# A change to a kernel

A Trainium2 kernel in Tile for eight cores. Each change is traced through the code before it is run; then its result is given, and at the end why.

## The inputs

From the reference program:

~~~python
D_MODEL = 1024
BATCH = 1
SEQ = 1024
DEPTH = 1
GLA_HEADS = 4
GLA_V = D_MODEL // 2
GLA_DV = GLA_V // GLA_HEADS
GLA_DK = GLA_DV // 2
GLA_QK = GLA_HEADS * GLA_DK
GLA_GATE_RANK = 16
GLA_GATE_NORMALIZER = 16.0
HGRN_HEADS = 4
HGRN_V = D_MODEL - GLA_V
HGRN_DV = HGRN_V // HGRN_HEADS
HGRN_DK = 128
HGRN_K = HGRN_HEADS * HGRN_DK
MIX_WIDTH = GLA_V + HGRN_V
CHUNK = 64
D_FF = 4 * D_MODEL
N_MOD = 6
EPS = 1e-6
IN_SPLITS = (GLA_QK, GLA_QK, GLA_V, GLA_GATE_RANK, GLA_V,
             HGRN_K, HGRN_K, HGRN_V, HGRN_V)
IN_WIDTH = sum(IN_SPLITS)
IN_OFFSETS = [int(o) for o in np.cumsum(IN_SPLITS)[:-1]]
kernel_name = "hymba_style_gla_hgrn2_adaln_layer"
_drawn_inputs = setup_float32
def setup_float32(seed: int = 0) -> dict:
    key = jax.random.key(0)
    ks = jax.random.split(key, 14)
    nrm = jax.random.normal
    f32 = jnp.float32
    return {
        "x": nrm(ks[0], (BATCH, SEQ, D_MODEL), f32),
        "c": nrm(ks[1], (BATCH, D_MODEL), f32),
        "w_ada": nrm(ks[2], (DEPTH, D_MODEL, N_MOD * D_MODEL), f32) * (D_MODEL ** -0.5),
        "b_ada": nrm(ks[3], (DEPTH, N_MOD * D_MODEL), f32) * 0.02,
        "w_in": nrm(ks[4], (DEPTH, D_MODEL, IN_WIDTH), f32) * (D_MODEL ** -0.5),
        "gla_gate_w2": nrm(ks[5], (DEPTH, GLA_GATE_RANK, GLA_QK), f32) * (GLA_GATE_RANK ** -0.5),
        "gla_gate_b2": nrm(ks[6], (DEPTH, GLA_QK), f32) * 0.02,
        "gla_norm_g": 1.0 + 0.02 * nrm(ks[7], (DEPTH, GLA_DV), f32),
        "hgrn_lb_logits": nrm(ks[8], (DEPTH + 1, HGRN_K), f32) * 0.1,
        "hgrn_norm_g": 1.0 + 0.02 * nrm(ks[9], (DEPTH, HGRN_DV), f32),
        "w_out": nrm(ks[10], (DEPTH, MIX_WIDTH, D_MODEL), f32) * (MIX_WIDTH ** -0.5),
        "w_mlp1": nrm(ks[11], (DEPTH, D_MODEL, D_FF), f32) * (D_MODEL ** -0.5),
        "w_mlp2": nrm(ks[12], (DEPTH, D_FF, D_MODEL), f32) * (D_FF ** -0.5),
        "final_norm_g": 1.0 + 0.02 * nrm(ks[13], (D_MODEL,), f32),
    }
def setup_float32(seed=0):
    import zlib
    import numpy as np
    out = dict(_drawn_inputs(seed))
    spreads = {}
    factors = {'gla_gate_b2': 8.0,
     'gla_norm_g': 8.0,
     'hgrn_lb_logits': 8.0,
     'hgrn_norm_g': 8.0,
     'final_norm_g': 2.838}
    for name, (base, spread) in spreads.items():
        noise = np.random.default_rng([zlib.crc32(name.encode()), seed]).standard_normal(out[name].shape)
        drawn = base * np.exp(spread * noise) if base else spread * noise
        out[name] = __import__('jax').numpy.asarray(drawn.astype(out[name].dtype))
    for name, factor in factors.items():
        out[name] = (out[name] * factor).astype(out[name].dtype)
    return out
def setup_inputs():
    return {k: jnp.asarray(v).astype(jnp.bfloat16) for k, v in setup_float32(0).items()}
~~~

## The kernel

This version passes the check below.

~~~python
import ml_dtypes
import numpy as np
import concourse.bass as bass
import concourse.tile as tile
from concourse import mybir
from concourse.expressions import smax, smin
from concourse.libnrt import get_dma_mask_from_physical, logical_to_physical_core_id
from concourse.replica_groups import PhysicalAddress
from contextlib import ExitStack
F32 = mybir.dt.float32
BF16 = mybir.dt.bfloat16
ACT = mybir.ActivationFunctionType
ALU = mybir.AluOpType
AX = mybir.AxisListType
ENG = mybir.EngineType
ALL = ("core_a", "core_b", "hbm")
GROUPS = [list(range(8))]
EPS = 1e-6
def input_shard_spec():
    return {
        "c": (None, ALL),
        "w_ada": (None, ALL, None),
    }
def _core_table():
    tab = np.zeros((8, 128, 8), np.float32)
    for r in range(8):
        h = float(r >= 4)
        g = 1.0 - h
        tab[r, :, 0] = h
        tab[r, :, 1] = g
        tab[r, :, 3] = -h
        tab[r, :, 4] = np.log(1.0 if h else 0.25)
        tab[r, :, 6] = 1.0 if h else 1.0 / 16.0
        tab[r, :, 7] = -tab[r, :, 6]
    return tab
def kernel(tc, ins, outs):
    nc = tc.nc
    out = outs[0]
    x, c, w_ada, b_ada = ins["x"], ins["c"], ins["w_ada"], ins["b_ada"]
    w_in, w2g, b2g = ins["w_in"], ins["gla_gate_w2"], ins["gla_gate_b2"]
    w_out, w_m1, w_m2 = ins["w_out"], ins["w_mlp1"], ins["w_mlp2"]
    core_tab = nc.inline_tensor(_core_table(), name="core_tab")
    mask_np = np.zeros((128, 64), np.float32)
    for s in range(128):
        mask_np[s, s % 64:] = 1.0
    cst_np = np.concatenate([np.eye(128, dtype=np.float32), mask_np], axis=1).astype(ml_dtypes.bfloat16)
    cst_d = nc.inline_tensor(cst_np, name="cst")
    pid = nc.partition_id(engines=[ENG.SP, ENG.Activation, ENG.Pool])
    mx = smax(pid - 4, 0)
    g = smin(smax(pid - 3, 0), 1)
    hd = pid - g * 4
    odd = pid % 2
    def at(v, hi):
        return nc.s_assert_within(v, 0, hi)
    with ExitStack() as st:
        per = st.enter_context(tc.tile_pool(name="per", bufs=1))
        psA = st.enter_context(tc.tile_pool(name="psA", bufs=1, space=bass.MemoryType.PSUM))
        early = per
        def bank(nm, tag, dt=F32):
            return psA.tile([128, 512 if dt == F32 else 1024], dt, name=nm, tag=tag)
        def ptile(sh, dt, nm, **kw):
            return per.tile(list(sh), dt, name=nm, **kw)
        mg0 = ptile([128, 8, 16], F32, "mg0")
        mg1 = ptile([128, 8, 32], F32, "mg1")
        mT = [ptile([128, 8, 64], BF16, f"mT{h}") for h in range(2)]
        h2x = [ptile([128, 2, 8, 64], BF16, f"h2x{h}") for h in range(2)]
        prx = [ptile([128, 8, 64], F32, f"prx{h}") for h in range(2)]
        xT = [[ptile([128, 8, 4, 64], BF16, f"xT{h}{b}") for b in range(2)] for h in range(2)]
        every = [ptile([128, 8, 512], BF16, f"every{h}") for h in range(2)]
        ones = ptile([128, 128], BF16, "ones")
        nc.vector.memset(ones[:], 1.0)
        nc.vector.memset(every[0][:], 0.0)
        nc.vector.memset(every[1][:, 0:2, :], 0.0)
        ms = ExitStack()
        ms.enter_context(tc.manual_schedule(engines={ENG.PE, ENG.Activation, ENG.DVE, ENG.SP, ENG.Pool}))
        tab = ptile([128, 8], F32, "tab")
        nc.gpsimd.dma_start(out=tab[:], in_=core_tab[bass.ds(pid, 1), :, :].rearrange("o p f -> (o p) f"))
        w2t = ptile([128, 128], BF16, "w2t")
        lrT = ptile([128, 8, 128], BF16, "lrT")
        b2t = ptile([1, 128], BF16, "b2t")
        nc.gpsimd.memset(w2t[:], 0.0)
        nc.gpsimd.memset(b2t[:], 0.0)
        nc.gpsimd.memset(lrT[:], 0.0)
        nc.gpsimd.dma_start(out=w2t[0:16, 0:64], in_=w2g[0, :, bass.ds(at(hd * 64, 192), 64)])
        nc.gpsimd.dma_start(out=b2t[:, 0:64], in_=b2g[:, bass.ds(at(hd * 64, 192), 64)])
        bada_t = ptile([48, 128], BF16, "bada_t")
        nc.gpsimd.dma_start(out=bada_t[:], in_=b_ada[0, :].rearrange("(j p) -> j p", p=128))
        cx = ExitStack()
        cc = cx.enter_context(tc.collective(
            replica_groups=GROUPS, shared_outs=[mg0[:], mg1[:], mT[0][:], mT[1][:], *(t[:] for p in xT for t in p),
                                               *(t[:, 1] for t in h2x), *(t[:] for t in prx), *(e[:] for e in every)], sems=14))
        big = []
        def after(i, j, why):
            tc.add_manual_dep(
                i.ins, j.ins.name,
                mybir.DependencyInfo(mybir.DependencyClass.Sync, mybir.DependencyReason.DATA), reason=why)
        def load(dst, src, depth=3):
            i = nc.sync.dma_start(out=dst, in_=src)
            big.append(i)
            if len(big) > depth:
                after(i, big[-1 - depth], "limit the loads in flight")
            return i
        def wcols(off, n):
            return w_in[0, :, bass.ds(at(off, 3600 - n), n)].rearrange("(k p) f -> p k f", p=128)
        xo = ptile([128, 1024], BF16, "xo")
        nc.sync.dma_start(out=xo[0:64, :], in_=x[0, bass.ds(at(pid * 64, 448), 64), :])
        nc.scalar.dma_start(out=xo[64:128, :], in_=x[0, bass.ds(at(pid * 64 + 512, 960), 64), :])
        c_t = ptile([128, 1], BF16, "c_t")
        nc.sync.dma_start(out=c_t[:], in_=c[0, :].rearrange("(p o) -> p o", o=1))
        wa0 = ptile([128, 2048], BF16, "wa0", tag="wa0")
        cst = ptile([128, 192], BF16, "cst")
        nc.sync.dma_start(out=cst[:], in_=cst_d[:, :])
        ident, mask = cst[:, 0:128], cst[:, 128:192]
        wlr = ptile([128, 8, 16], BF16, "wlr")
        nc.sync.dma_start(out=wlr[:], in_=w_in[0, :, 1024:1040].rearrange("(k p) f -> p k f", p=128))
        nc.sync.dma_start(out=wa0[:], in_=w_ada[0, :, 0:2048])
        wz = ptile([128, 8, 128], BF16, "wz")
        wq = ptile([128, 8, 128], BF16, "wq")
        wv = ptile([128, 8, 128], BF16, "wv")
        wg = ptile([128, 8, 128], BF16, "wg")
        nc.sync.dma_start(out=wz[:], in_=wcols(pid * 128 + 1552, 128))
        lbl = ptile([128, 2], BF16, "lbl")
        ng = ptile([128, 2], BF16, "ng")
        for i in range(2):
            nc.sync.dma_start(
                out=lbl[:, i:i + 1],
                in_=ins["hgrn_lb_logits"][i, bass.ds(at(hd * 128, 384), 128)].rearrange("(p o) -> p o", o=1))
        nc.sync.dma_start(out=ng[:, 0:1], in_=ins["gla_norm_g"][0, :].rearrange("(p o) -> p o", o=1))
        nc.sync.dma_start(out=ng[:, 1:2], in_=ins["hgrn_norm_g"][0, :].rearrange("(p o) -> p o", o=1))
        flagH, flagG = tab[:, 0:1], tab[:, 1:2]
        ones1 = ptile([1, 512], BF16, "ones1")
        nc.vector.memset(ones1[:], 1.0)
        epsc = ptile([128, 1], F32, "epsc")
        nc.vector.memset(epsc[:], EPS)
        scz = []
        for h in range(2):
            z = ptile([128, 4, 128], BF16, f"scz{h}")
            nc.vector.memset(z[:], 0.0)
            scz.append(z)
        nc.scalar.preload_act_table_set("natural_log_exp_and_others")
        xs = ptile([128, 2], F32, "xs")
        sj = ptile([128, 1024], BF16, "sj")
        ct = ptile([128, 1], F32, "ct")
        nc.scalar.activation(sj[:, 0:512], xo[:, 0:512], ACT.Square, accum_out=xs[:, 0:1])
        nc.vector.scalar_tensor_tensor(sj[:, 512:], xo[:, 512:], 1.0, xo[:, 512:], ALU.mult, ALU.mult, accum_out=xs[:, 1:2])
        xr = ptile([128, 1], F32, "xr")
        nc.vector.tensor_tensor(xr[:], xs[:, 0:1], xs[:, 1:2], ALU.add)
        nc.scalar.activation(ct[:], c_t[:], ACT.Exp, scale=-1.0)
        nc.vector.tensor_scalar(ct[:], ct[:], 1.0, None, op0=ALU.add)
        nc.vector.reciprocal(ct[:], ct[:])
        cs = ptile([128, 1], BF16, "cs")
        nc.vector.tensor_tensor(cs[:], c_t[:], ct[:], ALU.mult)
        nc.scalar.activation(xr[:], xr[:], ACT.Ln, scale=1.0 / 1024, bias=epsc[:])
        nc.scalar.activation(xr[:], xr[:], ACT.Exp, scale=-0.5)
        xn = ptile([128, 1024], BF16, "xn")
        nc.vector.tensor_scalar(xn[:], xo[:], xr[:], None, op0=ALU.mult)
        def dummies(n):
            wm = bank(f"wm{len(warmed)}", "p2")
            warmed.append(n)
            for i in range(n):
                nc.tensor.matmul(wm[:, 0:128], ones[:], ones[:], start=True, stop=True)
        warmed = []
        dummies(40)
        pslr = bank("pslr", "p3", BF16)
        plv = pslr[:].rearrange("p (k c) -> p k c", k=8)
        for k in range(8):
            nc.tensor.transpose(plv[0:16, k, :], wlr[:, k, :], ident)
        nc.scalar.copy(lrT[0:16], plv[0:16])
        dummies(4)
        pst = bank("pst", "p0", BF16)
        ptv = pst[:].rearrange("p (k c) -> p k c", k=8)
        for k in range(8):
            nc.tensor.transpose(ptv[:, k, :], xn[:, k * 128:(k + 1) * 128], ident)
        xnT = [ptile([128, 8, 64], BF16, f"xnT{h}") for h in range(2)]
        nc.vector.tensor_copy(xnT[0][:], ptv[:, :, 0:64])
        psm = bank("psm", "p4")
        for j in range(16):
            nc.tensor.matmul(psm[:, j:j + 1], wa0[:, j * 128:(j + 1) * 128], cs[:], start=True, stop=True)
        mp0 = ptile([128, 16], F32, "mp0")
        mp_i = nc.vector.tensor_copy(mp0[:], psm[:, 0:16])
        nc.vector.tensor_scalar(w2t[:], w2t[:], flagG, None, op0=ALU.mult)
        inc = cc.remote_dma_broadcast_einops(mg0[:], mp0[:], remote_sem=cc.sems[0], repeat="R p f -> S p R f")
        cc.wait_inc(cc.sems[0], inc, acquire=[mg0[:]])
        def x_send(h):
            for b in range(2):
                inc = cc.remote_dma_broadcast_einops(
                    xT[h][b][:].rearrange("p r k c -> p r (k c)"), xnT[h][:, b * 4:b * 4 + 4, :].rearrange("p k c -> p (k c)"),
                    remote_sem=cc.sems[4 + 2 * h + b], repeat="R p f -> S p R f")
                cc.wait_inc(cc.sems[4 + 2 * h + b], inc, acquire=[xT[h][b][:]])
        x_send(0)
        psb = bank("psb", "p5", BF16)
        nc.tensor.transpose(psb[:, 0:48], bada_t[:], ident[0:48, 0:48])
        bad = ptile([128, 48], F32, "bad")
        nc.vector.tensor_copy(bad[:], psb[:, 0:48])
        identH = ptile([128, 128], BF16, "identH")
        nc.vector.tensor_scalar(identH[:], ident, flagH, None, op0=ALU.mult)
        dummies(3)
        wze = ptile([128, 8, 128], BF16, "wze")
        for hh in range(2):
            psz = bank(f"psz{hh}", f"p{6 + hh}")
            dummies(2 * hh)
            pzv = psz[:].rearrange("p (k c) -> p k c", k=4)
            for k in range(4):
                nc.tensor.matmul(pzv[:, k, :], lrT[:, hh * 4 + k, :], w2t[:], start=(k == 0), stop=False)
            nc.tensor.matmul(psz[:], identH[:], wz[:, hh * 4:hh * 4 + 4, :].rearrange("p k c -> p (k c)"), start=False, stop=True)
            nc.scalar.copy(wze[:, hh * 4:hh * 4 + 4, :], pzv)
        mod0 = ptile([128, 16], F32, "mod0")
        nc.vector.tensor_reduce(mod0[:], mg0[:].rearrange("p r j -> p j r"), axis=AX.X, op=ALU.add)
        nc.vector.tensor_tensor(mod0[:], mod0[:], bad[:, 0:16], ALU.add)
        m_i = nc.vector.tensor_scalar(mod0[:, 8:16], mod0[:, 8:16], 1.0, None, op0=ALU.add)
        xoT = ptile([128, 8, 128], BF16, "xoT")
        pso = bank("pso", "p1", BF16)
        pov = pso[:].rearrange("p (k c) -> p k c", k=8)
        for k in range(8):
            nc.tensor.transpose(pov[:, k, :], xo[:, k * 128:(k + 1) * 128], ident)
        dummies(2)
        nc.vector.tensor_scalar(b2t[:], b2t[:], tab[0:1, 1:2], None, op0=ALU.mult)
        def wqcols(off):
            return wcols(pid * 64 + mx * 64 + off, 64)
        i_ld = load(wq[:, :, 0:64], wqcols(g * 1296), depth=9)
        after(i_ld, mp_i, "behind the gather")
        load(wq[:, :, 64:128], wqcols(g * 1104 + 256), depth=9)
        load(wv[:], wcols(pid * 128 + g * 1552 + 512, 128), depth=9)
        i_wg = load(wg[:], wcols(pid * 128 + g * 1536 + 1040, 128), depth=9)
        grow = ptile([128, 512], BF16, "grow")
        for b in range(2):
            nc.sync.dma_start(
                out=grow[b * 64:(b + 1) * 64, :],
                in_=ins["final_norm_g"][b * 512:(b + 1) * 512].rearrange("(o f) -> o f", o=1).to_broadcast([64, 512]))
        wa1 = []
        for i in range(2):
            t = ptile([128, 2048], BF16, f"wa1_{i}")
            load(t[:], w_ada[0, :, 2048 + i * 2048:4096 + i * 2048])
            wa1.append(t)
        wo = [ptile([128, 4, 1024], BF16, f"wo{i}", tag=f"wo{i}") for i in range(2)]
        for i in range(4):
            load(wo[i // 2][:, (i % 2) * 2:(i % 2) * 2 + 2, :], w_out[0, i * 256:(i + 1) * 256, :].rearrange("(k p) f -> p k f", p=128))
        xm = [[ptile([128, 4, 512], BF16, f"xm{h}{b}") for b in range(2)] for h in range(2)]
        def x_mod(h, b, on_pool=()):
            for i in range(4):
                k = b * 4 + i
                d = xm[h][b][:, i, :].rearrange("p (r c) -> p r c", r=8)
                if i == 3:
                    nc.scalar.activation(d, xT[h][b][:, :, i, :], ACT.Identity, scale=mod0[:, 8 + k:9 + k], bias=mod0[:, k:k + 1])
                else:
                    eng = nc.gpsimd if i in on_pool else nc.vector
                    eng.tensor_scalar(d, xT[h][b][:, :, i, :], mod0[:, 8 + k:9 + k], mod0[:, k:k + 1], op0=ALU.mult, op1=ALU.add)
        k4 = ptile([128, 8], F32, "k4")
        lb, ck, ab, nck, gain = (k4[:, i:i + 1] for i in range(5))
        def consts():
            lf32 = ptile([128, 2], F32, "lf32")
            nc.vector.tensor_copy(lf32[:], lbl[:])
            lm = ptile([128, 1], F32, "lm")
            nc.vector.tensor_tensor(lm[:], lf32[:, 0:1], lf32[:, 1:2], ALU.max)
            nc.vector.tensor_scalar(lf32[:], lf32[:], lm[:], None, op0=ALU.subtract)
            nc.scalar.activation(lf32[:], lf32[:], ACT.Exp)
            gf = ptile([128, 2], F32, "gf")
            nc.vector.tensor_copy(gf[:], ng[:])
            nc.vector.tensor_tensor(gf[:, 0:1], gf[:, 0:1], flagG, ALU.mult)
            nc.vector.scalar_tensor_tensor(gain, gf[:, 1:2], flagH, gf[:, 0:1], ALU.mult, ALU.add)
            ls = ptile([128, 1], F32, "ls")
            nc.vector.tensor_tensor(ls[:], lf32[:, 0:1], lf32[:, 1:2], ALU.add)
            nc.vector.reciprocal(ls[:], ls[:])
            nc.vector.scalar_tensor_tensor(lb, lf32[:, 0:1], ls[:], flagH, ALU.mult, ALU.mult)
            nc.vector.scalar_tensor_tensor(ck, lf32[:, 1:2], ls[:], flagH, ALU.mult, ALU.mult)
            nc.vector.tensor_tensor(ab, lb, flagG, ALU.add)
            nc.vector.tensor_scalar(nck, ck, -1.0, None, op0=ALU.mult)
        zp, qp, gp, vp = [None] * 2, [None] * 2, [None] * 2, [None] * 2
        def proj(w, h, nm, tag, bias=None, at=None):
            ps = bank(f"ps_{nm}{h}", tag)
            for k in range(8):
                nc.tensor.matmul(ps[:], w[:, k, :], xm[h][k // 4][:, k % 4, :], start=(k == 0), stop=(k == 7 and bias is None))
                if at is not None and k in at:
                    at[k]()
            if bias is not None:
                nc.tensor.matmul(ps[:], bias[:], ones1[:], start=False, stop=True)
            return ps
        def proj_v(h, rows, tag):
            if rows[0] == 0:
                vp[h] = bank(f"vp{h}", tag)
            for r in rows:
                for k in range(8):
                    nc.tensor.matmul(vp[h][:, r * 128:(r + 1) * 128], xm[h][k // 4][:, k % 4, r * 128:(r + 1) * 128], wv[:, k, :], start=(k == 0), stop=(k == 7))
        def sb(nm, h, dt=BF16, sh=(128, 512)):
            return ptile(sh, dt, f"{nm}{h}")
        SG, W, WG, LF, CUM, EP, EM, RHO, QR, KR, KT, V, U = ([None, None] for _ in range(13))
        mids = ptile([128, 17], F32, "mids")
        def z_a(h):
            SG[h] = sb("sg", h, F32)
            W[h] = sb("w", h, F32)
            nc.scalar.activation(SG[h][:], zp[h][:], ACT.Abs)
            nc.scalar.activation(SG[h][:], SG[h][:], ACT.Exp, scale=-1.0)
            nc.scalar.activation(SG[h][:], SG[h][:], ACT.Ln, bias=1.0)
        def z_w(h):
            nc.vector.scalar_tensor_tensor(W[h][:], zp[h][:], 0.0, SG[h][:], ALU.min, ALU.subtract)
        def z_b(h):
            LF[h] = sb("lf", h, F32)
            nc.scalar.activation(SG[h][:], W[h][:], ACT.Exp)
            nc.scalar.activation(LF[h][:], SG[h][:], ACT.Ln, scale=ck, bias=ab)
        def z_wg(h):
            WG[h] = sb("wgt", h, F32)
            nc.vector.tensor_scalar(WG[h][:], W[h][:], flagG, None, op0=ALU.mult)
        def z_scan(h):
            CUM[h] = sb("cum", h, F32)
            init = 0.0 if h == 0 else CUM[0][:, 511:512]
            nc.vector.tensor_tensor_scan(CUM[h][:], LF[h][:], WG[h][:], init, ALU.add, ALU.add)
            cv = CUM[h][:].rearrange("p (n c) -> p n c", c=64)
            mid = cv[:, :, 31:32]
            nc.vector.tensor_tensor(LF[h][:].rearrange("p (n c) -> p n c", c=64), cv, mid.to_broadcast([128, 8, 64]), ALU.subtract)
            nc.gpsimd.tensor_copy(mids[:, 1 + h * 8:9 + h * 8].unsqueeze(2), mid)
            RHO[h] = sb("rho", h, F32, (128, 8))
            lo = 1 - h
            nc.gpsimd.tensor_tensor(RHO[h][:, lo:8], mids[:, 1 + h * 8 + lo:9 + h * 8], mids[:, h * 8 + lo:8 + h * 8], ALU.subtract)
        def z_em(h):
            EM[h] = sb("em", h)
            nc.scalar.activation(EM[h][:], LF[h][:], ACT.Exp, scale=tab[:, 7:8])
            lo = 1 - h
            nc.scalar.activation(RHO[h][:, lo:8], RHO[h][:, lo:8], ACT.Exp, scale=tab[:, 6:7])
        def z_ep(h):
            EP[h] = sb("ep", h)
            nc.scalar.activation(EP[h][:], LF[h][:], ACT.Exp, scale=tab[:, 6:7], bias=tab[:, 4:5])
        def k_ts(h):
            KR[h] = sb("kr", h)
            nc.gpsimd.tensor_scalar(KR[h][:], SG[h][:], nck, ck, op0=ALU.mult, op1=ALU.add)
        def k_a(h):
            nc.vector.scalar_tensor_tensor(KR[h][0:64, :], qp[h][64:128, :], tab[0:64, 1:2], KR[h][0:64, :], ALU.mult, ALU.add)
        def sigm(dst, src, scale):
            t = ptile([128, 512], F32, f"sgm_{dst.tensor.name}", tag="sgm", bufs=2)
            nc.scalar.activation(t[:], src, ACT.Exp, scale=scale)
            def rest():
                nc.scalar.activation(t[:], t[:], ACT.Ln, bias=1.0)
                nc.scalar.activation(dst, t[:], ACT.Exp, scale=-1.0)
            return rest
        def q_act(h):
            QR[h] = sb("qr", h)
            return sigm(QR[h][:], qp[h][:], tab[:, 3:4])
        def q_pre(h):
            nc.vector.tensor_tensor(QR[h][:], QR[h][:], qp[h][:], ALU.mult)
        def k_fin(h):
            nc.vector.tensor_tensor(KR[h][:], KR[h][:], EM[h][:], ALU.mult)
        def q_fin(h):
            nc.vector.tensor_tensor(QR[h][:], QR[h][:], EP[h][:], ALU.mult)
        def v_evac(h, eng):
            V[h] = sb("v", h, BF16, (128, 4, 128))
            eng(V[h][:], vp[h][:].rearrange("p (r c) -> p r c", c=128))
        def g_act(h):
            U[h] = sb("u", h)
            sigm(U[h][:], gp[h][:], -1.0)()
        def g_mul(h):
            nc.vector.tensor_tensor(U[h][:], U[h][:], gp[h][:], ALU.mult)
        ktv = [None, None]
        def kt_pe(h):
            ktp = bank(f"ktp{h}", ("p2", "p6")[h], BF16)
            ktv[h] = ktp[:, 0:512].rearrange("p (r c) -> p r c", c=128)
            for r in range(4):
                nc.tensor.transpose(ktv[h][:, r, :], KR[h][:, r * 128:(r + 1) * 128], ident)
        def kt_ev(h, eng):
            KT[h] = sb("kt", h, BF16, (128, 4, 128))
            eng(KT[h][:], ktv[h])
        scv = [None, None]
        def sc_pe(h):
            scp = bank(f"scp{h}", f"p{6 + h}")
            scv[h] = scp[:, 0:256].rearrange("p (r c) -> p r c", c=64)
            for n in range(8):
                lo = (n % 2) * 64
                nc.tensor.matmul(scv[h][lo:lo + 64, n // 2, :], KR[h][:, n * 64:n * 64 + 64], QR[h][:, n * 64:n * 64 + 64], start=True, stop=True)
        def sc_ev(h):
            for lo in (0, 64):
                nc.vector.tensor_tensor(scz[h][lo:lo + 64, :, lo:lo + 64], scv[h][lo:lo + 64], mask[lo:lo + 64].unsqueeze(1).to_broadcast([64, 4, 64]), ALU.mult)
        up = [None, None]
        def u_pe(h):
            up[h] = []
            for par in range(2):
                lo = par * 64
                ub = bank(f"up{h}{par}", (("p4", "p0"), ("p5", "p0"))[h][par])
                uv = ub[:].rearrange("p (r c) -> p r c", c=128)
                for i in range(4):
                    nc.tensor.matmul(uv[:, i, :], KT[h][lo:lo + 64, i, :], V[h][lo:lo + 64, i, :], start=True, stop=True)
                up[h].append(uv)
        op = [None, None]
        Q = [None]
        TT = [[None] * 8, [None] * 8]
        def chain(h, fill):
            for n in range(8):
                u = up[h][n % 2][:, n // 2, :]
                Qn = ptile([128, 128], F32, f"Q{h}{n}", tag="Q", bufs=6)
                if h == 0 and n == 0:
                    nc.vector.tensor_copy(Qn[:], u)
                else:
                    T = ptile([128, 128], BF16, f"T{h}{n}", tag="T", bufs=8)
                    last = h == 1 and n == 7
                    if not last:
                        nc.vector.scalar_tensor_tensor(Qn[:], Q[0], RHO[h][:, n:n + 1], u, ALU.mult, ALU.add)
                    if n % 2 == 0 or n == 7:
                        nc.vector.tensor_scalar(T[:], Q[0], RHO[h][:, n:n + 1], None, op0=ALU.mult)
                    else:
                        nc.gpsimd.tensor_scalar(T[:], Q[0], RHO[h][:, n:n + 1], None, op0=ALU.mult)
                    TT[h][n] = T
                Q[0] = Qn[:]
                if n in fill:
                    fill[n]()
        def intra(h):
            op[h] = bank(f"op{h}", ("p2", "p4")[h])
            for i in range(4):
                nc.tensor.matmul(op[h][:, i * 128:i * 128 + 128], V[h][:, i, :], scz[h][:, i, :], start=(i == 0), stop=False)
        def inter(h):
            for n in range(8):
                if TT[h][n] is not None:
                    nc.tensor.matmul(op[h][:, n * 64:n * 64 + 64], TT[h][n][:], QR[h][:, n * 64:n * 64 + 64], start=False, stop=(n == 7))
        SQ = [None, None]
        def norm_a(h):
            SQ[h] = sb("sq", h)
            nc.scalar.activation(SQ[h][:], op[h][:], ACT.Square)
        def norm_u(h):
            nc.vector.scalar_tensor_tensor(U[h][:], op[h][:], gain, U[h][:], ALU.mult, ALU.mult)
        ssp = [None, None]
        mix = [None, None]
        def norm_pe(h):
            ssp[h] = bank(f"ssp{h}", "p0")
            nc.tensor.matmul(ssp[h][:], ones[:], SQ[h][:], start=True, stop=True)
        def norm_ln(h):
            nc.scalar.activation(W[h][:], ssp[h][:], ACT.Ln, scale=1.0 / 128, bias=epsc[:])
            nc.scalar.activation(SQ[h][:], W[h][:], ACT.Exp, scale=-0.5)
        def norm_b(h):
            mix[h] = nc.vector.tensor_tensor(U[h][:], U[h][:], SQ[h][:], ALU.mult)
            inc = cc.remote_dma_broadcast_einops(
                mT[h][:], U[h][:].rearrange("p (s f) -> p s f", s=8), remote_sem=cc.sems[2 + h], rearrange="R p S f -> S p R f")
            cc.wait_inc(cc.sems[2 + h], inc, acquire=[mT[h][:]])
        mod1 = ptile([128, 32], F32, "mod1")
        def mod_part():
            psm1 = bank("psm1", "p1")
            for j in range(32):
                nc.tensor.matmul(psm1[:, j:j + 1], wa1[j // 16][:, (j % 16) * 128:(j % 16 + 1) * 128], cs[:], start=True, stop=True)
            return psm1
        def mod_send(psm1):
            mp1 = ptile([128, 32], F32, "mp1")
            nc.scalar.copy(mp1[:], psm1[:, 0:32])
            inc = cc.remote_dma_broadcast_einops(mg1[:], mp1[:], remote_sem=cc.sems[1], repeat="R p f -> S p R f")
            cc.wait_inc(cc.sems[1], inc, acquire=[mg1[:]])
        def mod_a():
            nc.vector.tensor_reduce(mod1[:], mg1[:].rearrange("p r j -> p j r"), axis=AX.X, op=ALU.add)
        def mod_b():
            nc.vector.tensor_tensor(mod1[:], mod1[:], bad[:, 16:48], ALU.add)
            nc.vector.tensor_scalar(mod1[:, 16:24], mod1[:, 16:24], 1.0, None, op0=ALU.add)
        x1T = ptile([128, 8, 128], F32, "x1T")
        s2, ssq, ypv = [None, None], [None, None], [[None, None], [None, None]]
        def out_pe(h, b):
            yp = bank(f"yp{h}{b}", (("p2", "p0"), ("p3", "p4"))[h][b])
            yv = yp[:, 0:256].rearrange("p (m c) -> p m c", m=4)
            for m in range(4):
                for k in range(8):
                    lo = (b * 4 + m) * 128
                    nc.tensor.matmul(yv[:, m, :], wo[k // 4][:, k % 4, lo:lo + 128], mT[h][:, k, :], start=(k == 0), stop=(k == 7))
            ypv[h][b] = yv
        def out_x(h, b):
            rs = slice(h * 64, h * 64 + 64)
            if b == 0:
                s2[h] = ptile([128, 8, 64], BF16, f"s2{h}")
            for i in range(4):
                m = b * 4 + i
                nc.vector.scalar_tensor_tensor(x1T[:, m, rs], ypv[h][b][:, i, :], mod1[:, m:m + 1], xoT[:, m, rs], ALU.mult, ALU.add)
            nc.scalar.activation(s2[h][:, b * 4:b * 4 + 4, :], x1T[:, b * 4:b * 4 + 4, rs], ACT.Square)
        def out_ss(h):
            ssq[h] = bank(f"ssq{h}", ("p6", "p0")[h])
            for m in range(8):
                nc.tensor.matmul(ssq[h][:, 0:64], ones[:], s2[h][:, m, :], start=(m == 0), stop=(m == 7))
        r2 = [None, None]
        def out_ln(h):
            r2[h] = ptile([128, 64], F32, f"r2{h}")
            nc.scalar.activation(r2[h][:], ssq[h][:, 0:64], ACT.Ln, scale=1.0 / 1024, bias=epsc[:])
            nc.scalar.activation(r2[h][:], r2[h][:], ACT.Exp, scale=-0.5)
        def out_norm(h):
            rs = slice(h * 64, h * 64 + 64)
            hn = ptile([128, 8, 64], F32, f"hn{h}", tag=("wv", "wg")[h])
            nc.vector.tensor_tensor(hn[:], x1T[:, :, rs], r2[h][:].unsqueeze(1).to_broadcast([128, 8, 64]), ALU.mult)
            for m in range(8):
                d, sc, sh = h2x[h][:, 0, m, :], mod1[:, 16 + m:17 + m], mod1[:, 8 + m:9 + m]
                if m % 3 == 1:
                    nc.scalar.activation(d, hn[:, m, :], ACT.Identity, scale=sc, bias=sh)
                else:
                    (nc.gpsimd if m % 3 == 2 else nc.vector).tensor_scalar(d, hn[:, m, :], sc, sh, op0=ALU.mult, op1=ALU.add)
        def pair_send(dst, src, sem):
            for arm in tc.SwitchCoreId([ENG.Pool]):
                peer = logical_to_physical_core_id(arm.logical ^ 1, arm.node_id_4)
                m = get_dma_mask_from_physical(arm.pa.phys, peer)
                assert m == 0xFFFF
                pa = PhysicalAddress.from_phys(peer, node_id=arm.node_id_4)
                cc.remote_dma(dst, src, remote_sem=cc.sems[sem], pid=pa.pnc, routing_id=pa.rid, dma_engine_mask=m)
        def pair_wait(dst, sem):
            cc.wait_inc(cc.sems[sem], 16, acquire=[dst])
        uh = []
        nb = [0]
        def mlp1(h, js, sides, mid=None, sq=True):
            pu = bank(f"pu{nb[0]}", ("p2", "p1", "p6", "p2", "p2", "p1", "p6", "p3")[nb[0]])
            n = 64 * len(sides)
            pv = pu[:].rearrange("p (j c) -> p j c", c=n)
            lo = sides[0] * 64
            for jj, j in enumerate(js):
                for k in range(8):
                    nc.tensor.matmul(pv[:, jj, :], w1[j // 2][:, k, (j % 2) * 128:(j % 2 + 1) * 128],
                                     h2x[h][:, sides[0]:sides[-1] + 1, k, :], start=(k == 0), stop=(k == 7))
                if mid is not None and jj == 3:
                    mid()
            ur = ptile([128, 512], BF16, f"ur{nb[0]}", tag=f"kt{nb[0] % 2}")
            nb[0] += 1
            uv = ur[:].rearrange("p (j c) -> p j c", c=n)
            def square():
                nc.scalar.activation(ur[:], pu[:], ACT.Relu)
                nc.vector.tensor_tensor(uh[h][:, js[0]:js[-1] + 1, lo:lo + n], uv, uv, ALU.mult)
            if sq:
                square()
            return square
        def mlp2(dst, h, j, m, lo, n, start, stop):
            nc.tensor.matmul(dst, w2[m // 4 * 4 + j // 4][:, j % 4, (m % 4) * 128:(m % 4 + 1) * 128], uh[h][:, j, lo:lo + n], start=start, stop=stop)
        pw = []
        xp = []
        def gated(h, b, src, eng):
            for i in range(4):
                m = b * 4 + i
                if eng is nc.scalar:
                    nc.scalar.activation(pw[h][:, m, :], src[:, i, :], ACT.Copy, scale=mod1[:, 24 + m:25 + m])
                else:
                    nc.vector.tensor_scalar(pw[h][:, m, :], src[:, i, :], mod1[:, 24 + m:25 + m], None, op0=ALU.mult)
        x2T = []
        sq2 = []
        ssf = []
        pf = []
        def fin_x(h):
            nc.vector.tensor_tensor(xp[h][:], x1T[:, :, h * 64:h * 64 + 64], prx[h][:], ALU.add)
        def fin_ev(h, m, src):
            nc.vector.scalar_tensor_tensor(x2T[h][:, m, :], src, mod1[:, 24 + m:25 + m], xp[h][:, m, :], ALU.mult, ALU.add)
        def fin_sq(h, lo, n):
            nc.scalar.activation(sq2[h][:, lo:lo + n, :], x2T[h][:, lo:lo + n, :], ACT.Square)
        def fin_pe(h, m):
            for o in (0, 64):
                nc.tensor.matmul(ssf[h][o:o + 64, 0:1], sq2[h][:, m, :], ones[:, 0:1], start=(m == 0), stop=(m == 7))
            o = (m // 4) * 64
            nc.tensor.transpose(pf[h][o:o + 64, (m % 4) * 128:(m % 4 + 1) * 128], x2T[h][:, m, :], ident)
        fin = [None, None]
        def fin_out(h):
            rf = ptile([128, 1], F32, f"rf{h}")
            nc.scalar.activation(rf[:], ssf[h][:, 0:1], ACT.Ln, scale=1.0 / 1024, bias=epsc[:])
            nc.scalar.activation(rf[:], rf[:], ACT.Exp, scale=-0.5)
            fin[h] = ptile([128, 512], BF16, f"fin{h}", tag=f"kr{h}")
            nc.vector.scalar_tensor_tensor(fin[h][:], pf[h][:, 0:512], rf[:], grow[:], ALU.mult, ALU.mult)
        def gather(h):
            for arm in tc.SwitchCoreId([ENG.Pool]):
                rank = arm.logical % 8
                node = arm.node_id_4
                base = arm.logical - rank
                root = logical_to_physical_core_id(base, node)
                if rank == 0:
                    nc.gpsimd.tensor_copy(every[h][:, 0, :], fin[h][:])
                    inbound = 0
                    for src in range(1, 8):
                        m = get_dma_mask_from_physical(logical_to_physical_core_id(base + src, node), root)
                        inbound += bin(m).count("1")
                    cc.wait_inc(cc.sems[12 + h], inbound, acquire=[every[h][:]])
                else:
                    pa = PhysicalAddress.from_phys(root, node_id=node)
                    cc.remote_dma(
                        every[h][:, rank, :], fin[h][:], remote_sem=cc.sems[12 + h], pid=pa.pnc, routing_id=pa.rid,
                        dma_engine_mask=get_dma_mask_from_physical(arm.pa.phys, root))
            for b in range(2):
                nc.sync.dma_start(
                    out=out[0, h * 512:(h + 1) * 512, b * 512:(b + 1) * 512].rearrange("(r j) f -> j r f", j=64),
                    in_=every[h][b * 64:(b + 1) * 64, :, :])
        dve, act = nc.vector.tensor_copy, nc.scalar.copy
        x_mod(0, 0)
        x_mod(0, 1)
        ev_i = nc.scalar.copy(xnT[1][:], ptv[:, :, 64:128])
        after(i_wg, ev_i, "behind the gather")
        x_send(1)
        nc.gpsimd.memset(every[1][:, 2:5, :], 0.0)
        zp[0] = proj(wze, 0, "z", "p4", b2t)
        qp[0] = proj(wq, 0, "q", "p6")
        consts()
        z_a(0)
        z_w(0)
        z_wg(0)
        z_b(0)
        x_mod(1, 0)
        k_ts(0)
        x_mod(1, 1, on_pool=(0, 1))
        proj_v(0, (0, 1, 2, 3), "p0")
        nc.scalar.copy(xoT[:], pov)
        z_scan(0)
        v_evac(0, act)
        q_rest = q_act(0)
        z_em(0)
        k_a(0)
        k_fin(0)
        q_rest()
        z_ep(0)
        def g0_kt():
            gp[0] = proj(wg, 0, "g", "p3")
            kt_pe(0)
            kt_ev(0, dve)
        zp[1] = proj(wze, 1, "z", "p5", b2t, at={3: g0_kt, 5: lambda: u_pe(0)})
        q_pre(0)
        g_act(0)
        z_a(1)
        def qs():
            q_fin(0)
            sc_pe(0)
        psm1 = mod_part()
        def sm():
            sc_ev(0)
            mod_send(psm1)
        chain(0, {1: qs, 4: sm})
        nc.gpsimd.memset(every[1][:, 5:8, :], 0.0)
        qp[1] = proj(wq, 1, "q", "p7")
        intra(0)
        inter(0)
        norm_a(0)
        g_mul(0)
        norm_u(0)
        norm_pe(0)
        norm_ln(0)
        z_w(1)
        mod_a()
        norm_b(0)
        z_wg(1)
        mod_b()
        w1 = []
        for i in range(8):
            t = ptile([128, 8, 256], BF16, f"w1_{i}")
            i_ld = load(t[:], w_m1[0, :, bass.ds(at(odd * 2048 + i * 256, 3840), 256)].rearrange("(k p) f -> p k f", p=128))
            if i == 3:
                after(i_ld, mix[0], "let the exchange pass")
            w1.append(t)
        w2 = []
        for i in range(8):
            t = ptile([128, 4, 512], BF16, f"w2_{i}", tag=("xT00", "xT01", "xT10", "xT11", "wa1_0", "wa1_1", "xm10", "xm11")[i])
            load(t[:], w_m2[0, bass.ds(at(odd * 2048 + (i % 4) * 512, 3584), 512), (i // 4) * 512:(i // 4 + 1) * 512].rearrange(
                "(k p) f -> p k f", p=128))
            w2.append(t)
        z_b(1)
        k_ts(1)
        proj_v(1, (0, 1, 2, 3), "p1")
        z_scan(1)
        q_act(1)()
        def out0():
            out_pe(0, 0)
            out_pe(0, 1)
        v_evac(1, act)
        z_em(1)
        gp[1] = proj(wg, 1, "g", "p3", at={3: out0})
        out_x(0, 0)
        out_x(0, 1)
        out_ss(0)
        out_ln(0)
        z_ep(1)
        k_a(1)
        k_fin(1)
        kt_pe(1)
        out_norm(0)
        pair_send(h2x[0][:, 1], h2x[0][:, 0], 8)
        kt_ev(1, dve)
        q_pre(1)
        q_fin(1)
        def us1():
            u_pe(1)
            sc_pe(1)
        uh[:] = [ptile([128, 16, 128], BF16, f"uh{h}", tag=f"xm0{h}") for h in range(2)]
        square = mlp1(0, range(0, 8), (0,), sq=False, mid=us1)
        g_act(1)
        chain(1, {1: lambda: sc_ev(1)})
        square()
        pair_wait(h2x[0][:, 1], 8)
        intra(1)
        def inter1():
            inter(1)
            norm_a(1)
            g_mul(1)
            norm_u(1)
        def ss1():
            norm_pe(1)
            norm_ln(1)
            norm_b(1)
        mlp1(0, range(8, 16), (0,), mid=inter1)
        ss1()
        mlp1(0, range(0, 8), (1,))
        mlp1(0, range(8, 16), (1,))
        def ya_pe(b, mid=None):
            y = bank(f"ya{b}", ("p5", "p7")[b])
            yv = y[:].rearrange("p (m c) -> p m c", c=128)
            for i0 in (0, 2):
                for j0 in (0, 8):
                    for i in (i0, i0 + 1):
                        for j in range(j0, j0 + 8):
                            mlp2(yv[:, i, :], 0, j, b * 4 + i, 0, 128, i == 0 and j == 0, i == 3 and j == 15)
                if i0 == 0 and mid is not None:
                    mid()
            gated(0, b, yv[:, :, 64:128], nc.scalar)
            ya.append(yv)
        pw[:] = [ptile([128, 8, 64], F32, f"pw{h}", tag=f"sg{h}") for h in range(2)]
        xp[:] = [ptile([128, 8, 64], F32, f"xp{h}", tag=f"cum{h}") for h in range(2)]
        ya = []
        def out1():
            for b in range(2):
                out_pe(1, b)
                out_x(1, b)
        def ss2():
            out_ss(1)
            out_ln(1)
            out_norm(1)
            pair_send(h2x[1][:, 1], h2x[1][:, 0], 9)
        ya_pe(0, mid=out1)
        ss2()
        ya_pe(1)
        pair_send(prx[0][:], pw[0][:], 10)
        pair_wait(h2x[1][:, 1], 9)
        mlp1(1, range(0, 8), (0,))
        mlp1(1, range(0, 8), (1,))
        pair_wait(prx[0][:], 10)
        x2T[:] = [ptile([128, 8, 64], BF16, f"x2T{h}", tag=("wa0", "wz")[h]) for h in range(2)]
        sq2[:] = [ptile([128, 8, 64], BF16, f"sq2{h}", tag=f"s2{h}") for h in range(2)]
        fin_x(0)
        mlp1(1, range(8, 16), (1,))
        for m in range(8):
            fin_ev(0, m, ya[m // 4][:, m % 4, 0:64])
        for q in range(2):
            fin_sq(0, q * 4, 4)
        mlp1(1, range(8, 16), (0,))
        for b in range(2):
            y = bank(f"yc{b}", ("p4", "p0")[b])
            yv = y[:, 0:256].rearrange("p (m c) -> p m c", c=64)
            for i in range(4):
                for j in range(16):
                    mlp2(yv[:, i, :], 1, j, b * 4 + i, 64, 64, j == 0, j == 15)
            if b == 0:
                ssf[:] = [bank(f"ssf{h}", "p6") for h in range(2)]
                pf[:] = [bank(f"pf{h}", "p3", BF16) for h in range(2)]
                for m in range(8):
                    fin_pe(0, m)
                fin_out(0)
            gated(1, b, yv, (nc.scalar, nc.vector)[b])
        pair_send(prx[1][:], pw[1][:], 11)
        pair_wait(prx[1][:], 11)
        gather(0)
        for b in range(4):
            yb = bank(f"yb{b}", ("p2", "p1", "p5", "p7")[b])
            for i in range(2):
                for j in range(16):
                    mlp2(yb[:, i * 64:(i + 1) * 64], 1, j, 2 * b + i, 0, 64, j == 0, j == 15)
            if b == 0:
                fin_x(1)
            for i in range(2):
                fin_ev(1, 2 * b + i, yb[:, i * 64:(i + 1) * 64])
            fin_sq(1, 2 * b, 2)
        for m in range(8):
            fin_pe(1, m)
        fin_out(1)
        gather(1)
        cx.close()
        ms.close()
~~~

## The check

Each version is built for the chip and then run in the instruction-level simulator with its race detector on. The run must end, and the outputs must be finite and agree with the reference within bounds. A version can fail by a data race, a semaphore race, a deadlock, NaN or inf, wrong values, a read of memory that it has not written, or a refusal by the build. The simulator fills memory that was never written with NaN and refuses most reads of bytes that still belong to an earlier tile. Tile gives a tile its slot at its first write; tiles of one tag take their slots in the order in which the code first writes them, while other ready work may be reordered; a deadlock over slots is found when the kernel is built.

## Change 1, to the kernel above

~~~diff
--- before.py
+++ after.py
@@ -70,6 +70,8 @@
         ones = ptile([128, 128], BF16, "ones")
         nc.vector.memset(ones[:], 1.0)
         nc.vector.memset(every[0][:], 0.0)
+        rst = ptile([128, 8], F32, "rst")
+        nc.vector.memset(rst[:], 0.0)
         nc.vector.memset(every[1][:, 0:2, :], 0.0)
         ms = ExitStack()
         ms.enter_context(tc.manual_schedule(engines={ENG.PE, ENG.Activation, ENG.DVE, ENG.SP, ENG.Pool}))
@@ -88,7 +90,7 @@
         cx = ExitStack()
         cc = cx.enter_context(tc.collective(
             replica_groups=GROUPS, shared_outs=[mg0[:], mg1[:], mT[0][:], mT[1][:], *(t[:] for p in xT for t in p),
-                                               *(t[:, 1] for t in h2x), *(t[:] for t in prx), *(e[:] for e in every)], sems=14))
+                                               *(t[:, 1] for t in h2x), *(t[:] for t in prx), *(e[:] for e in every), rst[:]], sems=15))
         big = []
         def after(i, j, why):
             tc.add_manual_dep(
@@ -536,35 +538,40 @@
                 nc.tensor.matmul(ssf[h][o:o + 64, 0:1], sq2[h][:, m, :], ones[:, 0:1], start=(m == 0), stop=(m == 7))
             o = (m // 4) * 64
             nc.tensor.transpose(pf[h][o:o + 64, (m % 4) * 128:(m % 4 + 1) * 128], x2T[h][:, m, :], ident)
-        fin = [None, None]
-        def fin_out(h):
-            rf = ptile([128, 1], F32, f"rf{h}")
-            nc.scalar.activation(rf[:], ssf[h][:, 0:1], ACT.Ln, scale=1.0 / 1024, bias=epsc[:])
-            nc.scalar.activation(rf[:], rf[:], ACT.Exp, scale=-0.5)
-            fin[h] = ptile([128, 512], BF16, f"fin{h}", tag=f"kr{h}")
-            nc.vector.scalar_tensor_tensor(fin[h][:], pf[h][:, 0:512], rf[:], grow[:], ALU.mult, ALU.mult)
-        def gather(h):
+        fin = [ptile([128, 512], BF16, f"fin{h}") for h in range(2)]
+        rf = [ptile([128, 1], F32, f"rf{h}") for h in range(2)]
+        def fin_r(h):
+            nc.scalar.activation(rf[h][:], ssf[h][:, 0:1], ACT.Ln, scale=1.0 / 1024, bias=epsc[:])
+            nc.scalar.activation(rf[h][:], rf[h][:], ACT.Exp, scale=-0.5)
+        def gather(moves, sem, last=True):
             for arm in tc.SwitchCoreId([ENG.Pool]):
                 rank = arm.logical % 8
                 node = arm.node_id_4
                 base = arm.logical - rank
                 root = logical_to_physical_core_id(base, node)
                 if rank == 0:
-                    nc.gpsimd.tensor_copy(every[h][:, 0, :], fin[h][:])
+                    for dst, src in moves:
+                        nc.gpsimd.tensor_copy(dst(0), src)
                     inbound = 0
                     for src in range(1, 8):
                         m = get_dma_mask_from_physical(logical_to_physical_core_id(base + src, node), root)
                         inbound += bin(m).count("1")
-                    cc.wait_inc(cc.sems[12 + h], inbound, acquire=[every[h][:]])
+                    acquired = {0: every[0], 1: every[1], 2: rst}[sem]
+                    counts[sem, arm.logical] = counts.get((sem, arm.logical), 0) + inbound * len(moves)
+                    if last:
+                        cc.wait_inc(cc.sems[12 + sem], counts[sem, arm.logical], acquire=[acquired[:]])
                 else:
                     pa = PhysicalAddress.from_phys(root, node_id=node)
-                    cc.remote_dma(
-                        every[h][:, rank, :], fin[h][:], remote_sem=cc.sems[12 + h], pid=pa.pnc, routing_id=pa.rid,
-                        dma_engine_mask=get_dma_mask_from_physical(arm.pa.phys, root))
-            for b in range(2):
-                nc.sync.dma_start(
-                    out=out[0, h * 512:(h + 1) * 512, b * 512:(b + 1) * 512].rearrange("(r j) f -> j r f", j=64),
-                    in_=every[h][b * 64:(b + 1) * 64, :, :])
+                    for dst, src in moves:
+                        cc.remote_dma(
+                            dst(rank), src, remote_sem=cc.sems[12 + sem], pid=pa.pnc, routing_id=pa.rid,
+                            dma_engine_mask=get_dma_mask_from_physical(arm.pa.phys, root))
+        counts = {}
+        def piece(lo, n, c0, w):
+            return (lambda r: every[1][lo:lo + n, r, c0:c0 + w], fin[1][lo:lo + n, c0:c0 + w])
+        def fin_piece(lo, n, c0, w, last):
+            nc.vector.tensor_tensor(fin[1][lo:lo + n, c0:c0 + w], pf[1][lo:lo + n, c0:c0 + w], grow[lo:lo + n, c0:c0 + w], ALU.mult)
+            gather([piece(lo, n, c0, w)], 1, last)
         dve, act = nc.vector.tensor_copy, nc.scalar.copy
         x_mod(0, 0)
         x_mod(0, 1)
@@ -723,22 +730,27 @@
         for q in range(2):
             fin_sq(0, q * 4, 4)
         mlp1(1, range(8, 16), (0,))
+        ssf[:] = [bank(f"ssf{h}", "p6") for h in range(2)]
+        pf[:] = [bank(f"pf{h}", "p3", BF16) for h in range(2)]
         for b in range(2):
             y = bank(f"yc{b}", ("p4", "p0")[b])
             yv = y[:, 0:256].rearrange("p (m c) -> p m c", c=64)
             for i in range(4):
                 for j in range(16):
                     mlp2(yv[:, i, :], 1, j, b * 4 + i, 64, 64, j == 0, j == 15)
-            if b == 0:
-                ssf[:] = [bank(f"ssf{h}", "p6") for h in range(2)]
-                pf[:] = [bank(f"pf{h}", "p3", BF16) for h in range(2)]
-                for m in range(8):
-                    fin_pe(0, m)
-                fin_out(0)
+                if b == 0 and i == 1:
+                    for m in range(8):
+                        fin_pe(0, m)
+                    fin_r(0)
+                    nc.vector.scalar_tensor_tensor(fin[0][:], pf[0][:, 0:512], rf[0][:], grow[:], ALU.mult, ALU.mult)
+                    gather([(lambda r: every[0][:, r, :], fin[0][:])], 0)
+                    for q in range(2):
+                        nc.sync.dma_start(
+                            out=out[0, 0:512, q * 512:(q + 1) * 512].rearrange("(r j) f -> j r f", j=64),
+                            in_=every[0][q * 64:(q + 1) * 64, :, :])
             gated(1, b, yv, (nc.scalar, nc.vector)[b])
         pair_send(prx[1][:], pw[1][:], 11)
         pair_wait(prx[1][:], 11)
-        gather(0)
         for b in range(4):
             yb = bank(f"yb{b}", ("p2", "p1", "p5", "p7")[b])
             for i in range(2):
@@ -746,12 +758,34 @@
                     mlp2(yb[:, i * 64:(i + 1) * 64], 1, j, 2 * b + i, 0, 64, j == 0, j == 15)
             if b == 0:
                 fin_x(1)
+            if b == 2:
+                for m in range(4):
+                    fin_pe(1, m)
+                fin_piece(0, 64, 0, 512, False)
+            if b == 3:
+                for m in (4, 5):
+                    fin_pe(1, m)
+                fin_piece(64, 64, 0, 256, False)
             for i in range(2):
                 fin_ev(1, 2 * b + i, yb[:, i * 64:(i + 1) * 64])
-            fin_sq(1, 2 * b, 2)
-        for m in range(8):
+                if b == 3:
+                    fin_sq(1, 2 * b + i, 1)
+            if b < 3:
+                fin_sq(1, 2 * b, 2)
+        for m in (6, 7):
             fin_pe(1, m)
-        fin_out(1)
-        gather(1)
+        fin_r(1)
+        fin_piece(64, 64, 256, 256, True)
+        gather([(lambda r: rst[:, r:r + 1], rf[1][:])], 2)
+        for q in range(4):
+            for p in (2 * q, 2 * q + 1):
+                if p in (2, 3, 7):
+                    nc.scalar.activation(every[1][:, p, :], every[1][:, p, :], ACT.Copy, scale=rst[:, p:p + 1])
+                else:
+                    nc.vector.tensor_scalar(every[1][:, p, :], every[1][:, p, :], rst[:, p:p + 1], None, op0=ALU.mult)
+            for b in range(2):
+                nc.sync.dma_start(
+                    out=out[0, 512 + q * 128:640 + q * 128, b * 512:(b + 1) * 512].rearrange("(r j) f -> j r f", j=64),
+                    in_=every[1][b * 64:(b + 1) * 64, 2 * q:2 * q + 2, :])
         cx.close()
         ms.close()
~~~

### Trace

1. Hunks in order.
 - New `rst` [128,8] F32, zeroed on Vector.
 - `rst[:]` joins `shared_outs`; `sems` goes from 14 to 15.
 - `fin_out` and the old `gather` are replaced. `fin` and `rf` become tiles with their own tags instead of `fin` on `kr{h}`. New names: `fin_r`, `gather(moves, sem, last)`, `counts`, `piece`, `fin_piece`.
 - `ssf` (p6) and `pf` (p3) handles are made before the yc loop. `fin_pe(0, m)` and gather 0 move to b=0, i=1 inside it.
 - `gather(0)` after `pair_wait(prx[1][:], 11)` is removed.
 - In and right after the yb loop, half 1 is transposed and sent in three unscaled pieces. `rf[1]` is gathered into `rst` on `sems[14]`, and every core scales `every[1]` in place before four pairs of output DMAs.

2. Space. Per partition, rounded to 32 bytes:
 - Exchange and early tiles, `mg0` through `every` (512+1024+2048+4096+4096+16384+16384): 44544.
 - `ones` through `wa0`: 53824.
 - Through `wz`, `wq`, `wv`, `wg`: 62656. Through `xn` and `xnT`: 72096. Through `grow`: 77792.
 - `wa1`, `wo`, `xm` bring 118752.
 - `k4`, constants, `mids`, and the five F32 pairs: 139488. `rho`, then em/ep/qr/kr: 147744. v, kt, u, sgm, Q, T, sq: 165152.
 - `mod1`, `mp1`, `x1T`, `s2`, `r2`: 172064. `w1` 32768: 204832. `rf`: 204896.
 - The change adds 2×1024 for `fin` and 32 for `rst`: 206976. The usable space stated in the Trainium skill's SBUF page is about 208 KiB, so about 5,900 bytes remain.

3. Is `rst` written before it is read on all cores? Non-root cores never receive into it, yet all run `scale=rst[:, p:p+1]`. The line `nc.vector.memset(rst[:], 0.0)` covers all 8 columns. Their `every[1]` is covered by memsets 0:2, 2:5 and 5:8, so they compute 0×0 and stay finite. On the root, column 0 comes from `tensor_copy(dst(0), src)` with `dst(0)=rst[:,0:1]`, and columns 1..7 from ranks 1..7.

4. Could a remote write to root's `rst` or `every[1]` precede the root's memset? The `rst` memset precedes the root's later Vector work such as `mp0`, whose broadcast every rank awaits before `mod0`. The last `every[1]` memset sits in Pool's stream before `k_ts(1)`, whose result `k_a(1)` on DVE takes up ahead of the root's `mT[1]` send and several later exchanges. The first piece leaves a rank only in the yb loop, after all `mT` data was consumed. The memset of 5:8 precedes those exchanges by the same margin as before relative to half 1: `norm_b(1)` and the root's part of `mT[1]` lie between.

5. Transposes and readiness, half 1.
 - Trip b=0 writes x2T m=0,1 and `fin_sq(1, 0, 2)`. Trip b=1 writes m=2,3 and squares 2,3.
 - Trip b=2 first runs `fin_pe(1, m)` for m=0..3, all ready. These have o=0 and columns 0..511, so `pf[1][0:64, 0:512]` is full when `fin_piece(0, 64, 0, 512, False)` reads it. It then makes m=4,5 and squares 4,5.
 - Trip b=3 runs m=4,5: o=64, columns 0..255, matching `fin_piece(64, 64, 0, 256, False)`. Then m=6,7 are made, each squared singly with `fin_sq(1, 2 * b + i, 1)`.
 - After the loop m=6,7 fill rows 64.., columns 256..511. The last piece reads exactly those. No column is missed.

6. PSUM. The `ssf[1]` group starts at m=0 and stops at m=7, now spread across yb matmuls. Those use p2, p1, p5, p7, never p6, so no `first_mm` clears its bits. The two outputs o=0 and o=64 lie in different quadrants, and the zero region is per bank × quadrant. The transposes clear bits only in p3, where nothing accumulates. For half 0, p6 was last pu6 and p3 pu7; both are released by their Relu, which precedes. `ssf[1]` and `pf[1]` are first written at b=2, after `fin_r(0)` and the `fin[0]` product have read the earlier tiles.

7. Does DVE reading `pf[1][64:128, 0:256]` collide with PE writing m=6,7 into the same bank and quadrants? Both name one tile. Tile orders any two engines on one bank of a tensor, and manual ordering fixes issue order but does not remove dependencies. PE waits for the read.

8. yc0 is interrupted between i=1 and i=2. The i=1 group ended with j=15, and i=2 opens with `j == 0` in p4; the inserted instructions touch p6 and p3. Safe.

9. Operands. `fin_piece` has one PSUM input (`pf`, read as bf16) and SBUF `grow`, both beginning at partition 0 or 64 with the output. Pool copies only SBUF `fin`, `rf`. Scaling uses an F32 [128,1] scalar on bf16 data in SBUF; in-place overlap is exact, not shifted. ACT Copy with a pointer scale is the form in `gated`.

10. Semaphore 13. Per piece each of seven sources adds its mask's bit count; suppose 16 each, 112. `counts[1, root]` goes 112, 224, 336, and only the third call waits. Can a wait for 336 be met early? All increments to that semaphore sum to 336, so every piece must have landed. Does a 64-partition piece add fewer? Likely not: the inbound formula counts mask bits only, so it holds. Waiting absolutely or relatively gives the same result, since there is one wait. Semaphores 12 and 14 each have one move: 112, one wait. `sems[14]` exists with `sems=15`.

11. Name check in `gather`: `for src in range(1, 8)` rebinds `src` after the copies, harmlessly. `counts` is bound before the first call. `len(moves)` is 1.

12. Deadlock? The root's Pool now waits on `sems[12]` before its `pair_send(prx[1][:], pw[1][:], 11)`. Rank 1 issues its half 0 send before `pair_wait(prx[1][:], 11)`, needing `prx[0]` (semaphore 10, sent by the root earlier). Other ranks do likewise, and none needs the root's later send for half 0. In the tail, non-roots wait on nothing from the root after semaphore 11, so 13 and 14 are always met.

13. Races on `every[1]`. The root's Pool copies touch slot 0 only; remote pieces touch slots 1..7. Scaling follows the acquire of `every[1]` and of `rst`. Each output DMA reads `2 * q:2 * q + 2`, both scaled just above by ACT or DVE, and Tile tracks those writes. `fin[1]` pieces are disjoint, so no later product overwrites a source in flight.

14. Values. Partition p and p+64 both hold token j, since `ssf` is duplicated for o=0 and 64. So `rst[p, r]` is the factor for `every[1][p, r, :]`. Rows 512+128q..639+128q as (r j) with r=2 match slots 2q, 2q+1: q=0 gives 512..639, q=3 gives 896..1023. The extra bf16 rounding before scaling is about one part in 256 or less, an ordinary size for this output.

15. Weighing. No step ends in a fault. The riskiest new access is the read of `every[1]` after three sends on one semaphore; `cc.wait_inc(cc.sems[12 + sem], counts[sem, arm.logical], acquire=[acquired[:]])` with the full sum closes it. What remains is unseen builder behaviour for partial-partition remote sends. The forecast is a pass.

Verdict before the run: it passes the check (chance of passing: 87 in 100).

### Result

The version deadlocked.

~~~text
concourse.bass_interp.DeadlockException: Deadlock detected!
 Core 0 deadlocked waiting for Sem97 (barrier_Pool_Activation_PE_DVE_SP_release), sem=0 is_ge 1 in instruction I-18807
 Core 0 deadlocked waiting for Sem114 (collective_13_88), sem=240 is_ge 960 in instruction I-34463
~~~

## Trying a fix

Core 0 holds 240 on `collective_13_88`, slot 13, and waits for 960. The change's `counts[sem, arm.logical] = counts.get(...) + inbound * len(moves)` runs once per built root arm, and each core executes only one arm. 240 is three pieces of 80; 960 is twelve times 80. So four arms likely share one `arm.logical` (one per node), and the third call announces 720, 800, 880 and 960. Code after the join waits for the largest. Slots 12 and 14 share the slip: the root's later arms announce multiples of 80 for one move. The barrier wait on Sem97 likely follows. The repair can count moves once per call, outside the arms, and multiply by that arm's `inbound`. This needs no guess about which arm fields are distinct. The single final wait stays: waiting per piece would leave later pieces' increments unordered.

~~~diff
--- before.py
+++ after.py
@@ -545,4 +545,5 @@
             nc.scalar.activation(rf[h][:], rf[h][:], ACT.Exp, scale=-0.5)
         def gather(moves, sem, last=True):
+            counts[sem] = counts.get(sem, 0) + len(moves)
             for arm in tc.SwitchCoreId([ENG.Pool]):
                 rank = arm.logical % 8
@@ -558,7 +559,6 @@
                         inbound += bin(m).count("1")
                     acquired = {0: every[0], 1: every[1], 2: rst}[sem]
-                    counts[sem, arm.logical] = counts.get((sem, arm.logical), 0) + inbound * len(moves)
                     if last:
-                        cc.wait_inc(cc.sems[12 + sem], counts[sem, arm.logical], acquire=[acquired[:]])
+                        cc.wait_inc(cc.sems[12 + sem], inbound * counts[sem], acquire=[acquired[:]])
                 else:
                     pa = PhysicalAddress.from_phys(root, node_id=node)
~~~

Slot 13 now announces 3 times 80, the 240 that the failed run already delivered, and slots 12 and 14 announce 80 each in every root arm. All pieces therefore precede the scaling, and nothing waits for a count that no core sends. No tile or semaphore is added. The remaining risk is a race or value fault in the partial pieces or the in-place scaling, which the deadlock could have hidden; the trace's steps 5, 13 and 14 speak against it. Chance of passing: 88 in 100.

The patched version passed the check.

The pass bears out one count of moves kept outside the arms, multiplied by each arm's own `inbound`; it was not run on a chip. It does not show which arms shared a key; that part was a guess at code not printed. The patch cures the fault and gives up nothing: the three unscaled sends and the one final wait remain. The lines for slots 12 and 14 changed with it and were not tested alone.

## Why change 1 failed

The rule that decides the case: a core executes one arm, and a count announced there above the increments that the core receives is never reached. A Python total carried from arm to arm puts other arms' increments into the announced count. Before the change each arm announced its own freshly computed `inbound`, so nothing carried over. A chip would hang too, because the awaited count is never produced.

The trace in hindsight. Step 10 went wrong. It said "`counts[1, root]` goes 112, 224, 336", taking one update per piece. It never asked how often the arm body runs in one `gather` call, nor whether `(sem, arm.logical)` is unique per arm. The loop `for arm in tc.SwitchCoreId([ENG.Pool])`, the separate `node = arm.node_id_4` and the short key showed that the dictionary could carry state from arm to arm. Of `counts`, step 11 checked only that it was bound before the first call.

The supposed 16 bits per source was also false: 240 increments over three pieces make 80 for seven sources, not 112, so the true sum is 240, not 336. Step 10's figure of 112 for semaphores 12 and 14 falls for the same reason.

Step 12 said the root's Pool waits on `sems[12]` before `pair_send`. The default `cc.wait_inc` itself executes nothing and holds later accesses of the acquired buffer. Its closing claim that "13 and 14 are always met" is false: the increments arrive, but the total announced on `sems[13]` exceeds them, and `sems[14]` is counted under the same kind of key. Step 15 repeats the error when it says that no step ends in a fault and that the wait "with the full sum closes it", since the announced total was four times the full sum. The patched version announces the full sum itself.

To carry over. When a change keeps a Python total across the arms of a core switch, run the total through every arm that is built, check that its key separates all of them, and compare the count that each arm announces with the increments that a core running that arm really receives.
